# A change to a kernel

A Trainium2 kernel in Tile for eight cores. Each change is traced through the code before it is run; then its result is given, and at the end why.

## The inputs

From the reference program:

~~~python
D_MODEL = 1024
BATCH = 1
SEQ = 512
DEPTH = 2
N_A_LAYERS = DEPTH // 2
N_B_LAYERS = DEPTH - N_A_LAYERS
GDN_HEADS = 8
GDN_DK = 128
GDN_DV = 128
D_QK = GDN_HEADS * GDN_DK
D_VA = GDN_HEADS * GDN_DV
GDN_CONV_CH = 2 * D_QK + D_VA
GDN_IN = 2 * D_QK + 2 * D_VA + 2 * GDN_HEADS
CONV_WIDTH = 4
CHUNK = 64
MLA_HEADS = 8
Q_LORA = 512
KV_LORA = 256
D_NOPE = 128
D_ROPE = 64
D_V = 128
ROPE_THETA = 10000.0
Q_BLOCK = 128
N_EXPERTS = 64
TOP_K = 8
N_GROUPS = 8
TOPK_GROUPS = 4
D_EXPERT = 256
D_SHARED = 256
ROUTED_SCALE = 2.5
EXPERT_BLOCK = 128
DN_ALPHA = (2 * DEPTH) ** 0.25
DN_BETA = (8 * DEPTH) ** -0.25
EPS = 1e-6
LN_EPS = 1e-5
F32 = jnp.float32
kernel_name = 'yoco_gdn_mla_moe_deepnorm'
~~~

The reference program's inputs, by name, type and shape, before any split over the cores:

~~~text
x: bfloat16 [1, 512, 1024]
a_w_in: bfloat16 [1, 1024, 4112]
a_conv_w: bfloat16 [1, 4, 3072]
a_A_log: bfloat16 [1, 8]
a_dt_bias: bfloat16 [1, 8]
a_onorm_w: bfloat16 [1, 128]
a_w_out: bfloat16 [1, 1024, 1024]
b_w_dq: bfloat16 [1, 1024, 512]
b_qnorm_w: bfloat16 [1, 512]
b_w_uq: bfloat16 [1, 512, 1536]
b_w_o: bfloat16 [1, 1024, 1024]
kv_w_dkv: bfloat16 [1024, 320]
kv_norm_w: bfloat16 [256]
kv_w_ukv: bfloat16 [256, 2048]
ln1_g: bfloat16 [2, 1024]
ln1_b: bfloat16 [2, 1024]
ln2_g: bfloat16 [2, 1024]
ln2_b: bfloat16 [2, 1024]
moe_w_router: bfloat16 [2, 1024, 64]
moe_router_bias: bfloat16 [2, 64]
moe_w_gate: bfloat16 [2, 64, 1024, 256]
moe_w_up: bfloat16 [2, 64, 1024, 256]
moe_w_down: bfloat16 [2, 64, 256, 1024]
moe_ws_gate: bfloat16 [2, 1024, 256]
moe_ws_up: bfloat16 [2, 1024, 256]
moe_ws_down: bfloat16 [2, 256, 1024]
~~~

## The kernel

This version passes the check below. Parts that the changes do not touch are left out, as marked.

~~~python
import ml_dtypes
import numpy as np
from concourse import mybir
import concourse.bass as bass
from concourse.kernels.custom_comms.mesh import (
    tile_mesh_allgather_device,
    tile_mesh_alltoall_device,
)
AXES = ("core_a", "core_b", "hbm")
GROUPS = [list(range(8))]
DT = mybir.dt
BF, F16, F32 = DT.bfloat16, DT.float16, DT.float32
Alu = mybir.AluOpType
AF = mybir.ActivationFunctionType
AX = mybir.AxisListType
ALPHA = 4.0 ** 0.25
EPS = 1e-6
LN_EPS = 1e-5
NEG = -1e30
NBUF = 6
CAP = 128
MAXP = 4
def input_shard_spec():
    return {
        "a_A_log": (None, AXES),
        "a_dt_bias": (None, AXES),
        "b_w_uq": (None, None, AXES),
        "kv_w_ukv": (None, AXES),
        "moe_w_gate": (None, AXES, None, None),
        "moe_w_up": (None, AXES, None, None),
        "moe_w_down": (None, AXES, None, None),
    }
def _mask_pack():
    p = np.arange(128)
    j, i = p[:, None], p[None, :]
    m_eq = np.where(i >= j, 0.0, NEG)
    m_el = np.where(i > j, 0.0, NEG)
    m_ca = np.concatenate([np.zeros((128, 384)), np.where(i <= j, 0.0, NEG)], 1)
    lv = []
    for l in range(7):
        b = 1 << l
        lv.append(-((j // (2 * b) == i // (2 * b)) & ((j // b) % 2 == 0) & ((i // b) % 2 == 1)).astype(np.float32))
    sel = [np.repeat((p % 8 == n)[:, None].astype(np.float32), 128, 1) for n in range(8)]
    return np.concatenate([m_eq, m_el, m_ca] + lv + sel, 1).astype(ml_dtypes.bfloat16)
def _parity_pack():
    p, r = np.arange(128)[:, None], np.arange(8)[None, :]
    return np.where(p // 64 == r % 2, 2.5, 0.0).astype(np.float32)
def _rope_pack():
    inv = 1.0 / (10000.0 ** (np.arange(0, 64, 2, dtype=np.float32) / 64))
    ang = (np.arange(512, dtype=np.float32)[:, None] * inv[None, :]).astype(np.float32)
    cos, sin = np.cos(ang).T, np.sin(ang).T
    return np.concatenate([cos, cos, -sin, sin], 0).astype(np.float32)
def kernel(tc, ins, outs):
    nc = tc.nc
    V, S, G, T, D = nc.vector, nc.scalar, nc.gpsimd, nc.tensor, nc.sync
# ... lines 56 to 58 left out
    def bc(ap, shape):
        return ap.to_broadcast(shape)
    def wview(t):
        return t.rearrange("(k p) c -> p k c", p=128)
    with tc.sbuf_pool(name="main", bufs=1) as pool, tc.psum_pool(name="ps", bufs=4) as psum:
        uid = [0]
        SYNC = mybir.DependencyInfo(mybir.DependencyClass.Sync, mybir.DependencyReason.DATA)
        def load(out, in_, after=None, **kw):
            i = D.dma_start(out=out, in_=in_, **kw)
            if after is not None:
                tc.add_manual_dep(i.ins, after.ins.name, SYNC, reason="keep bulk loads off the exchanges")
            return i
        def sb(shape, dt, name):
            return pool.tile(shape, dt, name=name)
        one_tag = [False]
        def ps(shape=(128, 512), dt=F32, tag=None):
            uid[0] += 1
            tag = tag or ("ps" if one_tag[0] else ("ps", "pp", "pq", "pp")[uid[0] % 4])
            return psum.tile(list(shape), dt, name="ps%d" % uid[0], tag=tag, bufs=4 if tag == "pp" else 2)
        S.preload_act_table_set("natural_log_exp_and_others")
        x_tok = pool.tile([128, 4, 1024], BF, name="x_tok", tag="xa")
        w_in = wview(ins["a_w_in"][0])
        wab = sb([128, 8, 2], BF, "w_ab")
        for a in range(4):
            D.dma_start(out=x_tok[:, a, :], in_=ins["x"][0, a * 128:(a + 1) * 128, :])
        wq = pool.tile([128, 8, 4, 128], BF, name="w_in_qkvz", tag="yr")
        def load_w(n):
            D.dma_start(out=wq[:, :, n, :], in_=w_in[:, :, bass.ds(pid_d * 128 + n * 1024, 128)])
# ... lines 87 to 89 left out
        sc2 = sb([128, 2], BF, "sc2")
        D.dma_start(out=sc2[:, 0:1], in_=ins["a_A_log"][0:1, 0:1].to_broadcast([128, 1]))
        D.dma_start(out=sc2[:, 1:2], in_=ins["a_dt_bias"][0:1, 0:1].to_broadcast([128, 1]))
        load_w(1)
        convw = sb([128, 3, 4], BF, "convw")
        cw = ins["a_conv_w"][0].rearrange("w c -> c w")
        for n in range(3):
            D.dma_start(out=convw[:, n, :], in_=cw[bass.ds(pid_d * 128 + n * 1024, 128), :],
# ... lines 98 to 101 left out
        load_w(2)
        load_w(3)
        parb = sb([128, 8], F32, "parb")
        D.dma_start(out=parb[:], in_=nc.inline_tensor(_parity_pack(), name="ppack")[:, :])
        parc = sb([128, 1], F32, "parc")
        V.tensor_copy(parc[:], parb[:, bass.ds(pid_v, 1)])
        onorm = sb([128, 128], BF, "onorm")
        D.dma_start(out=onorm[:], in_=ins["a_onorm_w"][0:1, :].to_broadcast([128, 128]))
        rope = sb([128, 512], F32, "rope")
        D.dma_start(out=rope[:], in_=nc.inline_tensor(_rope_pack(), name="rpack")[:, :])
        w_out = pool.tile([128, 8, 1024], BF, name="w_out", tag="wo")
        D.dma_start(out=w_out[:], in_=wview(ins["a_w_out"][0]))
        lnrow = sb([70, 128], BF, "lnrow")
        for n, nm in enumerate(["ln1_g", "ln1_b", "ln2_g", "ln2_b"]):
            D.dma_start(out=lnrow[n * 16:(n + 1) * 16, :], in_=ins[nm][:, :].rearrange("l (k p) -> (l k) p", p=128))
        D.dma_start(out=lnrow[64:68, :], in_=ins["b_qnorm_w"][0].rearrange("(k p) -> k p", p=128))
        D.dma_start(out=lnrow[68:70, :], in_=ins["kv_norm_w"].rearrange("(k p) -> k p", p=128))
        moe_w = [{}, {}]
        def load_shared(l, after=None):
            o = moe_w[l]
            o["router"] = pool.tile([128, 8, 64], BF, name="w_router%d" % l, tag="router")
            load(o["router"][:], wview(ins["moe_w_router"][l]), after)
            o["rbias"] = pool.tile([128, 64], BF, name="rbias%d" % l)
            load(o["rbias"][:], ins["moe_router_bias"][l:l + 1, :].to_broadcast([128, 64]), after)
            o["sg"] = pool.tile([128, 8, 256], BF, name="sg%d" % l, tag="sg")
            o["su"] = pool.tile([128, 8, 256], BF, name="su%d" % l, tag="su")
            o["sd"] = pool.tile([128, 2, 1024], BF, name="sd%d" % l, tag="sd")
            load(o["sg"][:], wview(ins["moe_ws_gate"][l]), after)
            load(o["su"][:], wview(ins["moe_ws_up"][l]), after)
            load(o["sd"][:], wview(ins["moe_ws_down"][l]), after)
        def load_experts(l, es, after=None):
            o = moe_w[l]
            for e in es:
                gu = pool.tile([128, 8, 512], BF, name="gu%d_%d" % (e, l), tag="wgu", bufs=NBUF)
                load(gu[:, :, 0:256], wview(ins["moe_w_gate"][l, e]), after)
                load(gu[:, :, 256:512], wview(ins["moe_w_up"][l, e]), after)
                wd = pool.tile([128, 2, 1024], BF, name="wd%d_%d" % (e, l), tag="wd", bufs=NBUF)
                load(wd[:], wview(ins["moe_w_down"][l, e]), after)
                o["gu", e] = gu
                o["d", e] = wd
        load_shared(0)
        w_uq = sb([128, 4, 192], BF, "w_uq")
        D.dma_start(out=w_uq[:], in_=wview(ins["b_w_uq"][0]))
        w_ukv = sb([128, 2, 256], BF, "w_ukv")
        D.dma_start(out=w_ukv[:], in_=wview(ins["kv_w_ukv"]))
        load_experts(0, range(3))
        dif = sb([128, 128], F32, "dif")
        G.iota(dif[:], pattern=[[1, 128]], base=0, channel_multiplier=-1, allow_small_or_imprecise_dtypes=True)
        idf_t = sb([128, 128], F32, "idf_t")
        id_bf = sb([128, 128], BF, "id_bf")
        V.tensor_scalar(id_bf[:], dif[:], 0.0, None, op0=Alu.is_equal)
        id_h = sb([128, 128], F16, "id_h")
        V.tensor_scalar(id_h[:], dif[:], 0.0, None, op0=Alu.is_equal)
        V.tensor_scalar(idf_t[:], dif[:], 0.0, None, op0=Alu.is_equal)
        triu_t = sb([128, 128], F32, "triu_t")
        V.tensor_scalar(triu_t[:], dif[:], 0.0, None, op0=Alu.is_ge)
        ones_t = sb([128, 128], F32, "ones_t")
        G.memset(ones_t[:], 1.0)
        idf, triu, onesf = idf_t[:], triu_t[:], ones_t[:]
        msk_bf = msk[:, 0:2, :]
        caus = msk[:, 2:6, :].rearrange("p a b -> p (a b)")
        lvm = msk[:, 6:13, :]
        sel8 = msk[:, 13:21, :]
        mean_h = sb([128, 128], F16, "mean_h")
        G.memset(mean_h[:], 1.0 / 1024)
        mean_bf = sb([128, 128], BF, "mean_bf")
        G.memset(mean_bf[:], 1.0 / 1024)
        one_bf = sb([128, 128], BF, "one_bf")
        G.memset(one_bf[:], 1.0)
        one_h = sb([128, 128], F16, "one_h")
        G.memset(one_h[:], 1.0)
        tri_h = sb([128, 128], F16, "tri_h")
        V.tensor_scalar(tri_h[:], dif[:], 0.0, None, op0=Alu.is_gt)
        iota1 = sb([128, 128], F16, "iota1")
        G.iota(iota1[:], pattern=[[1, 128]], base=1, channel_multiplier=0, allow_small_or_imprecise_dtypes=True)
        tokid = sb([128, 4], F16, "tokid")
        G.iota(tokid[:], pattern=[[128, 4]], base=128, channel_multiplier=1, allow_small_or_imprecise_dtypes=True)
# ... lines 179 to 182 left out
        xds = [nc.dram_tensor("xdram%d" % l, [640, 1024], F16) for l in range(2)]
        yds = [nc.dram_tensor("ydram%d" % l, [640, 1024], F16) for l in range(2)]
# ... lines 185 to 191 left out
        diag = sb([128, 3, 4, 128], BF, "diag")
        def zero_fill(l, after=None):
            load(xds[l][0:128, :], zer[:], after)
            for a in range(5):
                load(yds[l][a * 128:(a + 1) * 128, :], zer[:], after)
        stage = [tc.sbuf_pool(name="gdn", bufs=1)]
        cur = [stage[0].__enter__()]
        def sb(shape, dt, name):
            return cur[0].tile(shape, dt, name=name)
        def next_stage(nm):
            stage[0].__exit__(None, None, None)
            stage[0] = tc.sbuf_pool(name=nm, bufs=1)
            cur[0] = stage[0].__enter__()
        man = tc.manual_schedule(engines={mybir.EngineType.Activation, mybir.EngineType.PE})
        man.__enter__()
# ... lines 207 to 213 left out
        hT = pool.tile([128, 8, 64], F32, name="hT_x", tag="h", bufs=2)
        V.tensor_copy(hT[:], xT[:, :, bass.ds(pid_v * 64, 64)])
        def proj_mm(n, p, ks):
            for k in ks:
                T.matmul(p[:], lhsT=wq[:, k, n, :], rhs=xT[:, k, :], start=(k == 0), stop=(k == 7))
        def conv_in(n, p):
            for w in range(4):
                V.tensor_scalar(diag[:, n, w, :], id_bf[:], cwf[:, n, w:w + 1], None, op0=Alu.mult)
            pr = cur[0].tile([128, 516], F16, name="proj%d" % n, tag="proj", bufs=2)
            G.memset(pr[:, 0:3], 0.0)
            V.tensor_copy(pr[:, 3:515], p[:])
            return pr
        def conv(n, pr, tag=None):
            p2 = ps(tag=tag)
            for w in range(4):
                T.matmul(p2[:], lhsT=diag[:, n, w, :], rhs=pr[:, w:w + 512], start=(w == 0), stop=(w == 3))
            return p2
        def act_silu(n, p2):
            o = sb([128, 512], F16, "qkv%d" % n)
            S.activation(o[:], p2[:], AF.Silu)
            return o
# ... lines 235 to 239 left out
        y = sb([128, 2, 4], F32, "y_ab")
        V.tensor_scalar(y[:, 0, :], pab[:, :, 0], sc2f[:, 1:2], None, op0=Alu.add)
        V.tensor_scalar(y[:, 1, :], pab[:, :, 1], -1.0, None, op0=Alu.mult)
        ny = sb([128, 2, 4], F32, "ny")
# ... lines 244 to 250 left out
        sp = sb([128, 2, 4], F32, "sp")
        V.scalar_tensor_tensor(sp[:], y[:], 0.0, lse[:], op0=Alu.max, op1=Alu.add)
        gl = sb([128, 4], F32, "gl")
        V.tensor_scalar(gl[:], sp[:, 0, :], expA[:, 0:1], -1.0, op0=Alu.mult, op1=Alu.mult)
# ... lines 255 to 281 left out
        sqk = cur[0].tile([128, 512], BF, name="sqk", tag="sq")
# ... lines 283 to 289 left out
        CLR, CKD, CGL, CB = 0, 1, 2, 3
# ... lines 291 to 313 left out
        rn = cur[0].tile([128, 2, 512], F32, name="rn")
# ... lines 315 to 319 left out
        EL = sb([128, 512], F16, "EL")
        EQ = sb([128, 512], F16, "EQ")
        RQ = sb([128, 512], F16, "RQ")
# ... lines 323 to 331 left out
        LT = sb([128, 4, 128], F16, "LT")
# ... lines 333 to 340 left out
        ltall = pool.tile([128, 7, 4, 128], F16, name="ltall", tag="xa")
        lts = []
        def level_mask(l, eng):
            t = ltall[:, l]
            eng.tensor_tensor(t, LT[:], bc(lvm[:, l:l + 1, :], [128, 4, 128]), op=Alu.mult)
            lts.append(t)
# ... lines 347 to 355 left out
        def snap(dst, src, l, q, nm, eng):
            t = cur[0].tile([128, 2, 128], F16, name="%s_%d_%d" % (nm, l, q), tag="%s%d" % (nm, q), bufs=2)
            (S.copy if eng is S else eng.tensor_copy)(t[:], src[:])
            dst[q] = t
# ... lines 360 to 368 left out
        def fill(l):
            if l == 3:
                held["vc"] = conv(2, pr2, tag="pq")
            elif l == 1:
                for c in range(4):
                    cs = slice(c * 128, (c + 1) * 128)
                    T.transpose(hold("k", [128, 4, 128], F16)[:, c, :], kn[:, cs], id_h[:])
            elif l in (2, 4):
                for c in range(l - 2, l):
                    for k in range(8):
                        T.matmul(hold("z", [128, 4, 128])[:, c, :], lhsT=xT[:, k, c * 128:(c + 1) * 128], rhs=wq[:, k, 3, :],
                                 start=(k == 0), stop=(k == 7))
                if l == 4:
                    T.matmul(hold("nq")[:], lhsT=one_bf[:], rhs=sqq[:], start=True, stop=True)
            elif l == 5:
                for c in range(4):
                    cs = slice(c * 128, (c + 1) * 128)
                    T.transpose(hold("v", [128, 4, 128], F16)[:, c, :], vT[0][:, cs], id_h[:])
        def side_work(l):
            if l == 1:
                S.preload_act_table_set("silu_and_others")
                qT.append(act_silu(0, pqc))
                V.tensor_tensor(kw[:], hold("k")[:], eb(CLR), op=Alu.mult)
            elif l == 2:
                V.tensor_tensor(kd[:], hold("k")[:], eb(CKD), op=Alu.mult)
                V.tensor_tensor(sqq[:], qT[0][:], qT[0][:], op=Alu.mult)
            elif l == 3:
                vT.append(act_silu(2, held["vc"]))
            elif l == 4:
                S.activation(zs[:], hold("z")[:], AF.Silu)
                S.preload_act_table_set("natural_log_exp_and_others")
                S.activation(rn[:, 1, :], hold("nq")[:], AF.Ln, bias=epsc[:, 0:1])
                S.activation(rn16[:, 1, :], rn[:, 1, :], AF.Exp, scale=-0.5, bias=epsc[:, 3:4])
                G.tensor_tensor(zs[:], zs[:], bc(onorm[:].unsqueeze(1), [128, 4, 128]), op=Alu.mult)
            elif l == 5:
                V.tensor_tensor(qn_[:], qT[0][:], rn16[:, 1, :], op=Alu.mult)
                G.tensor_tensor(qg[:], qn_[:], RQ[:], op=Alu.mult)
                V.tensor_tensor(vb[:], hold("v")[:], eb(CB), op=Alu.mult)
            elif l == 6:
                for c in range(4):
                    cs = slice(c * 128, (c + 1) * 128)
                    T.matmul(hold("kq")[:, cs], lhsT=kn[:, cs], rhs=qn_[:, cs], start=True, stop=True)
                V.tensor_tensor(attnT[:], hold("kq")[:], EQ[:], op=Alu.mult)
        sqq = cur[0].tile([128, 512], BF, name="sqq", tag="sq")
        qT, vT = [], []
        zs = sb([128, 4, 128], F32, "zs")
        held = {}
        def hold(nm, shape=(128, 512), dt=F32):
            if nm not in held:
                held[nm] = ps(shape, dt, tag="pq")
            return held[nm]
        qn_ = sb([128, 512], F16, "qn_")
        qg = sb([128, 512], F16, "qg")
        kw = pool.tile([128, 4, 128], F16, name="kw", tag="hhi", bufs=2)
        kd = pool.tile([128, 4, 128], F16, name="kd", tag="hhi", bufs=2)
        vb = pool.tile([128, 4, 128], F16, name="vb", tag="hlo", bufs=2)
        attnT = pool.tile([128, 512], F16, name="attnT", tag="hlo", bufs=2)
        eb = lambda n: bc(ecol[:, n, :].unsqueeze(2), [128, 4, 128])
        for l in range(1, 7):
            M1 = [None, None]
            for q in range(2):
                pm = ps([128, 2, 128], tag="ps")
                for i in range(2):
                    T.matmul(pm[:, i, :], lhsT=lts[l][:, q * 2 + i, :], rhs=Tm[q][:, i, :], start=True, stop=True)
                snap(M1, pm, l, q, "M1", S if q and l not in (2, 5) else V)
            fill(l)
            for q in range(2):
# ... lines 436 to 449 left out
        lnpq = pool.tile([128, 70], F32, name="lnpq")
# ... lines 451 to 462 left out
        vn0 = cur[0].tile([128, 128], F16, name="vn0", tag="vn", bufs=2)
        V.tensor_copy(vn0[:], pu[:, 0, :])
        V.tensor_copy(u[:, 1:4, :], pu[:, 1:4, :])
        ogT = pool.tile([128, 512], F16, name="ogT", tag="oT")
# ... lines 467 to 471 left out
        def put_og(c):
            pT = ps([128, 128], F16)
            T.transpose(pT[:], og[:, c, :], id_h[:])
            S.copy(ogT[:, c * 128:(c + 1) * 128], pT[:])
        for c in range(4):
            cs = slice(c * 128, (c + 1) * 128)
            vn = vn0 if c == 0 else cur[0].tile([128, 128], F16, name="vn%d" % c, tag="vn", bufs=2)
# ... lines 479 to 489 left out
            if c < 3:
                S16n = cur[0].tile([128, 128], F16, name="S16_%d" % c, tag="S16_", bufs=2)
                S32n = cur[0].tile([128, 128], F32, name="S32_%d" % c, tag="S32_", bufs=2)
# ... lines 493 to 495 left out
                else:
                    V.scalar_tensor_tensor(S16n[:], S32[:], ecol[:, CGL, c:c + 1], pS[:], op0=Alu.mult, op1=Alu.add)
                    V.scalar_tensor_tensor(S32n[:], S32[:], ecol[:, CGL, c:c + 1], pS[:], op0=Alu.mult, op1=Alu.add)
                S16, S32 = S16n, S32n
            S.activation(sq_j[:], po[:], AF.Square, accum_out=ssq[:, c:c + 1])
# ... lines 501 to 506 left out
        def exchange_heads(oT, nm):
            rec = pool.tile([128, 8, 64], F16, name="rec_" + nm, tag="rec")
            tile_mesh_alltoall_device(tc, rec[:], oT[:].rearrange("p (s t) -> p s t", s=8), "R p S t -> S p R t",
                                      replica_groups=GROUPS)
            return rec
        def out_proj(rec, w):
            p = ps([128, 8, 64])
            got = None
            for d in range(8):
                for h in range(8):
                    i_ = T.matmul(p[:, d, :], lhsT=w[:, h, d * 128:(d + 1) * 128], rhs=rec[:, h, :],
                                  start=(h == 0), stop=(h == 7))
                    got = got or i_
            return p, got
        def layer_norm(h_prev, p, which, l, nm):
            y32 = sb([128, 8, 64], F32, "y32" + nm)
            y16 = pool.tile([128, 8, 64], F16, name="y16" + nm, tag="oT")
            ysq = sb([128, 8, 64], BF, "ysq" + nm)
            st = ps([128, 2, 64])
            for q in range(2):
                hs = slice(q * 4, q * 4 + 4)
                V.scalar_tensor_tensor(y32[:, hs, :], h_prev[:, hs, :], ALPHA, p[:, hs, :], op0=Alu.mult, op1=Alu.add)
                V.tensor_copy(y16[:, hs, :], y32[:, hs, :])
                S.activation(ysq[:, hs, :], y32[:, hs, :], AF.Square)
            for d in range(8):
                T.matmul(st[:, 0, :], lhsT=mean_h[:], rhs=y16[:, d, :], start=(d == 0), stop=(d == 7))
            for d in range(8):
                T.matmul(st[:, 1, :], lhsT=mean_bf[:], rhs=ysq[:, d, :], start=(d == 0), stop=(d == 7))
            mu = sb([128, 64], F32, "mu" + nm)
            V.tensor_copy(mu[:], st[:, 0, :])
            m2 = sb([128, 64], F32, "m2" + nm)
            V.tensor_tensor(m2[:], mu[:], mu[:], op=Alu.mult)
            var = sb([128, 64], F32, "var" + nm)
            V.tensor_tensor(var[:], st[:, 1, :], m2[:], op=Alu.subtract)
            V.tensor_tensor(y32[:], y32[:], bc(mu[:].unsqueeze(1), [128, 8, 64]), op=Alu.subtract)
            rs = sb([128, 64], F32, "rs" + nm)
            S.activation(rs[:], var[:], AF.Ln, bias=epsc[:, 1:2])
            S.activation(rs[:], rs[:], AF.Exp, scale=-0.5)
            h = pool.tile([128, 8, 64], F32, name="h" + nm, tag="h", bufs=2)
            hi = pool.tile([128, 8, 64], F16, name="hhi" + nm, tag="hhi", bufs=2)
            lo = pool.tile([128, 8, 64], F16, name="hlo" + nm, tag="hlo", bufs=2)
            for q in range(2):
                hs = slice(q * 4, q * 4 + 4)
                V.tensor_tensor(y32[:, hs, :], y32[:, hs, :], bc(rs[:].unsqueeze(1), [128, 4, 64]), op=Alu.mult)
                for d in range(q * 4, q * 4 + 4):
                    g_, b_ = lnp[:, 2 * which, l, d:d + 1], lnp[:, 2 * which + 1, l, d:d + 1]
                    if d % 2 == 0:
                        S.activation(h[:, d, :], y32[:, d, :], AF.Identity, scale=g_, bias=b_)
                    else:
                        V.tensor_scalar(h[:, d, :], y32[:, d, :], g_, b_, op0=Alu.mult, op1=Alu.add)
                V.tensor_copy(hi[:, hs, :], h[:, hs, :])
                V.tensor_tensor(lo[:, hs, :], h[:, hs, :], hi[:, hs, :], op=Alu.subtract)
            return h, hi, lo
        def moe(l, h, hi, lo):
            W = moe_w[l]
            nm = "m%d" % l
            got_x = []
            pxs = ps([64, 8, 128], F16)
            for d in range(8):
# ... lines 566 to 581 left out
            S.preload_act_table_set("silu_and_others")
            V.tensor_scalar(sc[:], sc[:], 1.0, None, op0=Alu.add)
            V.reciprocal(sc[:], sc[:])
            bi = sb([128, 64], F32, "bi" + nm)
            V.tensor_tensor(bi[:], sc[:], W["rbias"][:], op=Alu.add)
            m8 = sb([128, 8, 8], F32, "m8" + nm)
            for g in range(8):
                V.max(m8[:, g, :], bi[:, g * 8:(g + 1) * 8])
            gs = sb([128, 8], F32, "gs" + nm)
            V.tensor_tensor(gs[:], m8[:, :, 0], m8[:, :, 1], op=Alu.add)
            gm = sb([128, 8], F32, "gm" + nm)
            V.max(gm[:], gs[:])
# ... lines 594 to 596 left out
            V.scalar_tensor_tensor(mb[:], bc(gk[:].unsqueeze(2), [128, 8, 8]), 1e30, bi[:].rearrange("p (g e) -> p g e", g=8),
                                   op0=Alu.mult, op1=Alu.add)
            t8 = sb([128, 8], F32, "t8" + nm)
            V.max(t8[:], mb[:].rearrange("p g e -> p (g e)"))
            wt = sb([128, 64], F32, "wt" + nm)
            ws = sb([128, 1], F32, "ws" + nm)
            V.scalar_tensor_tensor(wt[:], mb[:].rearrange("p g e -> p (g e)"), t8[:, 7:8], sc[:], op0=Alu.is_ge, op1=Alu.mult,
                                   accum_out=ws[:])
            V.tensor_scalar(ws[:], ws[:], 1e-20, None, op0=Alu.add)
            V.reciprocal(ws[:], ws[:])
            gate = sb([128, 64], F16, "gate" + nm)
            V.tensor_scalar(gate[:], wt[:], ws[:, 0:1], parc[:, 0:1], op0=Alu.mult, op1=Alu.mult)
            grec = sb([128, 8, 8], F16, "grec" + nm)
            tile_mesh_alltoall_device(tc, grec[:], gate[:].rearrange("p (s e) -> p s e", s=8), "R p S e -> S p R e",
                                      replica_groups=GROUPS)
            pgu = ps([128, 4, 64])
            for m in range(4):
                w = W["sg"] if m < 2 else W["su"]
                for d in range(8):
                    T.matmul(pgu[:, m, :], lhsT=w[:, d, (m % 2) * 128:(m % 2 + 1) * 128], rhs=hi[:, d, :],
                             start=(d == 0), stop=(d == 7))
            sgl = sb([128, 2, 64], F32, "sgl" + nm)
            S.activation(sgl[:], pgu[:, 0:2, :], AF.Silu)
            hs = sb([128, 2, 64], F16, "hs" + nm)
            V.tensor_tensor(hs[:], sgl[:], pgu[:, 2:4, :], op=Alu.mult)
            psh = ps([128, 8, 64])
            for d in range(8):
                for m in range(2):
                    T.matmul(psh[:, d, :], lhsT=W["sd"][:, m, d * 128:(d + 1) * 128], rhs=hs[:, m, :],
                             start=(m == 0), stop=(m == 1))
            res = sb([128, 8, 64], F32, "res" + nm)
            V.scalar_tensor_tensor(res[:], psh[:], 1.0 / ALPHA, h[:], op0=Alu.mult, op1=Alu.add)
            tg = sb([128, 4, 8, 2], F16, "tg" + nm)
            G.tensor_copy(tg[:, :, :, 0], bc(tokid[:].unsqueeze(2), [128, 4, 8]))
            g4 = grec[:].rearrange("p (c two) e -> p c two e", two=2)
            V.tensor_tensor(tg[:, :, :, 1], g4[:, :, 0, :], g4[:, :, 1, :], op=Alu.add)
            sel = sb([128, 4, 8], F16, "sel" + nm)
            V.tensor_scalar(sel[:], tg[:, :, :, 1], 0.0, None, op0=Alu.is_gt)
            ppos = ps([128, 4, 8])
            T.matmul(ppos[:], lhsT=tri_h[:], rhs=sel[:], start=True, stop=False)
            for c in range(3):
                T.matmul(ppos[:, c + 1:4, :], lhsT=one_h[:], rhs=bc(sel[:, c:c + 1, :], [128, 3 - c, 8]),
                         start=False, stop=(c == 2))
            posm = sb([128, 4, 8], F32, "posm" + nm)
            V.scalar_tensor_tensor(posm[:], ppos[:], 1.0, sel[:], op0=Alu.add, op1=Alu.mult)
            idx = sb([128, 8], DT.int32, "idx" + nm)
            wsl = sb([128, 8], F32, "wsl" + nm)
            pix = ps([128, 8, 2])
            def gather(pm, e_pm, e, px, ix, ws_, tgc, suffix):
                P = cur[0].tile([128, 4, 128], F16, name="P%s%s" % (suffix, nm), tag="P", bufs=2)
                for c in range(4):
                    V.tensor_scalar(P[:, c, :], iota1[:], pm[:, c, e_pm], None, op0=Alu.is_equal)
                for c in range(4):
                    T.matmul(px, lhsT=P[:, c, :], rhs=tgc(c), start=(c == 0), stop=(c == 3))
                V.tensor_scalar(ix, px[:, 0:1], prow[:, 0:1], None, op0=Alu.max)
                V.tensor_copy(ws_, px[:, 1:2])
                xg = cur[0].tile([128, 1024], F16, name="xg%s%s" % (suffix, nm), tag="xg", bufs=4)
                G.indirect_dma_start(out=xg[:], out_offset=None, in_=xdram[:, :],
                                     in_offset=bass.IndirectOffsetOnAxis(ap=ix, axis=0))
                return xg
            def st_in(xg, suffix):
                pxt = ps([128, 8, 128], F16)
                for d in range(8):
                    got_x.append(T.transpose(pxt[:, d, :], xg[:, d * 128:(d + 1) * 128], id_h[:]))
                xt = cur[0].tile([128, 8, 128], F16, name="xt%s%s" % (suffix, nm), tag="xt", bufs=2)
                V.tensor_copy(xt[:, 0:4, :], pxt[:, 0:4, :])
                S.copy(xt[:, 4:8, :], pxt[:, 4:8, :])
                return xt
            def st_gu(xt, gu, ws_, suffix):
                p = ps()
                for d in range(8):
                    T.matmul(p[:], lhsT=xt[:, d, :], rhs=gu[:, d, :], start=(d == 0), stop=(d == 7))
                sl = cur[0].tile([128, 256], F32, name="sl%s%s" % (suffix, nm), tag="sl", bufs=2)
                S.activation(sl[:], p[:, 0:256], AF.Silu)
                hu = cur[0].tile([128, 256], F16, name="hu%s%s" % (suffix, nm), tag="hu", bufs=2)
                V.scalar_tensor_tensor(hu[:], sl[:], ws_, p[:, 256:512], op0=Alu.mult, op1=Alu.mult)
                return hu
            def st_t(hu, suffix):
                p = ps([128, 2, 128], F16)
                for m in range(2):
                    T.transpose(p[:, m, :], hu[:, m * 128:(m + 1) * 128], id_h[:])
                ht = cur[0].tile([128, 2, 128], F16, name="ht%s%s" % (suffix, nm), tag="ht", bufs=2)
                V.tensor_copy(ht[:], p[:])
                return ht
            def st_dn(ht, wd, ix, suffix):
                Y = cur[0].tile([128, 1024], F16, name="Y%s%s" % (suffix, nm), tag="Y", bufs=2)
                for hh in range(2):
                    p = ps()
                    for m in range(2):
                        T.matmul(p[:], lhsT=ht[:, m, :], rhs=wd[:, m, hh * 512:(hh + 1) * 512],
                                 start=(m == 0), stop=(m == 1))
                    (S.copy if hh else V.tensor_copy)(Y[:, hh * 512:(hh + 1) * 512], p[:])
                G.indirect_dma_start(out=ydram[:, :], out_offset=bass.IndirectOffsetOnAxis(ap=ix, axis=0),
                                     in_=Y[:], in_offset=None, compute_op=Alu.add)
            Xg = [gather(posm, slice(e, e + 1), e, pix[:, e, :], idx[:, e:e + 1], wsl[:, e:e + 1],
                         lambda c, e=e: tg[:, c, e, :], "%d" % e) for e in range(4)]
            def more(e):
                Xg.append(gather(posm, slice(e, e + 1), e, pix[:, e, :], idx[:, e:e + 1], wsl[:, e:e + 1],
                                 lambda c, e=e: tg[:, c, e, :], "%d" % e))
            xt = {0: st_in(Xg[0], "0")}
            load_experts(l, range(4, 5), got_x[0])
            hu, ht = {}, {}
            for e in range(9):
                if e < 8:
                    hu[e] = st_gu(xt[e], W["gu", e], wsl[:, e:e + 1], "%d" % e)
                if e > 0:
                    ht[e - 1] = st_t(hu[e - 1], "%d" % (e - 1))
                if e + 1 < 8:
                    xt[e + 1] = st_in(Xg[e + 1], "%d" % (e + 1))
                    if e < 3:
                        load_experts(l, range(e + 5, e + 6), got_x[-1])
                    elif e == 4 and l == 0:
                        load_latent(got_x[-1])
                        load_shared(1, got_x[-1])
                if e > 0:
                    st_dn(ht[e - 1], W["d", e - 1], idx[:, e - 1:e], "%d" % (e - 1))
                if e + 4 < 8:
                    more(e + 4)
            pcnt = ps([128, 8])
            for c in range(4):
                T.matmul(pcnt[0:1, :], lhsT=one_h[:, 0:1], rhs=sel[:, c, :], start=(c == 0), stop=(c == 3))
            npass = sb([1, 9], F32, "npass" + nm)
            V.tensor_scalar(npass[:, 0:8], pcnt[0:1, :], float(CAP), None, op0=Alu.is_gt)
            for k in range(2, MAXP):
                V.scalar_tensor_tensor(npass[:, 0:8], pcnt[0:1, :], float(CAP * k), npass[:, 0:8],
                                       op0=Alu.is_gt, op1=Alu.add)
            V.reduce_max(npass[:, 8:9], npass[:, 0:8], axis=AX.X)
            npi = sb([1, 9], DT.int32, "npi" + nm)
            V.tensor_copy(npi[:], npass[:])
            most = nc.values_load(npi[0:1, 8:9], min_val=0, max_val=MAXP - 1)
            with tc.If(most > 0):
                for e in range(8):
                    n_e = nc.values_load(npi[0:1, e:e + 1], min_val=0, max_val=MAXP - 1)
                    with tc.For_i(0, n_e, 1):
                        V.tensor_scalar(posm[:, :, e], posm[:, :, e], -float(CAP), None, op0=Alu.add)
                        sfx = "f%d" % e
                        load_experts(l, [e])
                        pixf = ps([128, 2])
                        idxf = cur[0].tile([128, 1], DT.int32, name="idx%s%s" % (sfx, nm), tag="idxf")
                        wsf = cur[0].tile([128, 1], F32, name="wsl%s%s" % (sfx, nm), tag="wslf")
                        xg = gather(posm, slice(e, e + 1), e, pixf[:], idxf[:], wsf[:],
                                    lambda c, e=e: tg[:, c, e, :], sfx)
                        st_dn(st_t(st_gu(st_in(xg, sfx), W["gu", e], wsf[:], sfx), sfx), W["d", e], idxf[:], sfx)
            S.preload_act_table_set("natural_log_exp_and_others")
            yrec = pool.tile([64, 8, 1024], F16, name="yrec" + nm, tag="xa")
            tile_mesh_alltoall_device(tc, yrec[:], ydram[128:640, :], "R (S p) f -> S p R f", replica_groups=GROUPS)
            pr = ps([128, 8, 64])
            first = []
            for d in range(8):
                for r in range(8):
                    first.append(T.matmul(pr[:, d, :], lhsT=yrec[:, r, d * 128:(d + 1) * 128], rhs=id_h[0:64, 0:64],
                             start=(r == 0), stop=(r == 7)))
            return res, pr, first[0]
        lat_w = []
        def load_latent(after):
            w_dqkv = pool.tile([128, 8, 832], BF, name="w_dqkv", tag="wo")
            load(w_dqkv[:, :, 0:512], wview(ins["b_w_dq"][0]), after)
            load(w_dqkv[:, :, 512:832], wview(ins["kv_w_dkv"]), after)
            lat_w.append(w_dqkv)
        def ln_after_moe(l, h, hi, lo, nm):
            res, pr, first = moe(l, h, hi, lo)
            return layer_norm(res, pr, 1, l, nm) + (first,)
        rec0 = exchange_heads(ogT, "a")
        next_stage("moe0")
        p0, got_a = out_proj(rec0, w_out)
        zero_fill(0, got_a)
        load_experts(0, range(3, 4), got_a)
        h1, h1h, h1l = layer_norm(hT, p0, 0, 0, "a")
        h2, h2h, h2l, got_y = ln_after_moe(0, h1, h1h, h1l, "b")
        load_experts(1, range(2), got_y)
        next_stage("mla")
        man.__exit__(None, None, None)
        man = tc.manual_schedule(engines={mybir.EngineType.Activation, mybir.EngineType.PE})
        man.__enter__()
        w_dq, w_dkv = lat_w[0][:, :, 0:512], lat_w[0][:, :, 512:832]
        lat = [sb([128, 7, 64], F16, "lat%d" % i) for i in range(2)]
        pc = ps([128, 6, 64])
        pkr = ps([64, 2, 64])
        for m in range(6):
            for si, src in enumerate((h2h, h2l)):
                for d in range(8):
                    lw = w_dq[:, d, m * 128:(m + 1) * 128] if m < 4 else w_dkv[:, d, (m - 4) * 128:(m - 3) * 128]
                    T.matmul(pc[:, m, :], lhsT=lw, rhs=src[:, d, :], start=(si == 0 and d == 0), stop=(si == 1 and d == 7))
        for sw in range(2):
            for half in range(2):
                sh = half ^ sw
                for si, src in enumerate((h2h, h2l)):
                    for d in range(8):
                        T.matmul(pkr[half * 32:(half + 1) * 32, sw, :], lhsT=w_dkv[:, d, 256 + sh * 32:256 + sh * 32 + 32],
                                 rhs=src[:, d, :], start=(si == 0 and d == 0), stop=(si == 1 and d == 7),
                                 tile_position=(0, half * 32))
        rloc = sb([128, 64], F32, "rloc")
        G.tensor_copy(rloc[:], rope[:, bass.ds(pid_g * 64, 64)])
        rsin = sb([64, 64], F32, "rsin")
        G.tensor_copy(rsin[:], rloc[64:128, :])
        wsw = sb([128, 4, 128], BF, "wsw")
        G.tensor_copy(wsw[:, :, 0:64], w_uq[:, :, 128:192])
        G.tensor_copy(wsw[:, :, 64:96], w_uq[:, :, 160:192])
        G.tensor_copy(wsw[:, :, 96:128], w_uq[:, :, 128:160])
        lsq = sb([128, 6, 64], BF, "lsq")
# ... lines 797 to 811 left out
        kr2 = sb([64, 64], F32, "kr2")
        G.tensor_tensor(kr2[:], kr1[:, 0, :], kr1[:, 1, :], op=Alu.add)
        krl = sb([64, 64], F16, "krl")
        G.tensor_copy(lat[0][0:64, 6, :], kr2[:])
        G.tensor_copy(lat[0][64:128, 6, :], kr2[:])
        G.tensor_tensor(krl[:], kr2[:], lat[0][0:64, 6, :], op=Alu.subtract)
        G.tensor_copy(lat[1][0:64, 6, :], krl[:])
        G.tensor_copy(lat[1][64:128, 6, :], krl[:])
        V.tensor_tensor(lc[:, 0:4, :], lc[:, 0:4, :], bc(lrs[:, 0:1, :], [128, 4, 64]), op=Alu.mult)
        V.tensor_tensor(lc[:, 4:6, :], lc[:, 4:6, :], bc(lrs[:, 1:2, :], [128, 2, 64]), op=Alu.mult)
        S.copy(lat[0][:, 0:6, :], lc[:])
        lall = [pool.tile([128, 8, 7, 64], F16, name="lall%d" % i, tag=("xa", "yr")[i]) for i in range(2)]
        tile_mesh_allgather_device(tc, lall[0][:], lat[0][:], "R p k t -> S p R k t", replica_groups=GROUPS)
        V.tensor_tensor(lat[1][:, 0:6, :], lc[:], lat[0][:, 0:6, :], op=Alu.subtract)
        tile_mesh_allgather_device(tc, lall[1][:], lat[1][:], "R p k t -> S p R k t", replica_groups=GROUPS)
        pkn, pq, pqr = ps(), ps(), ps()
        got_lat = None
        for part in range(2):
            la = lall[part]
            for k in range(2):
                i_ = T.matmul(pkn[:], lhsT=w_ukv[:, k, 0:128], rhs=la[:, :, 4 + k, :], start=(part + k == 0), stop=(part + k == 2))
                got_lat = got_lat or i_
            for k in range(4):
                T.matmul(pq[:], lhsT=w_uq[:, k, 0:128], rhs=la[:, :, k, :], start=(part + k == 0), stop=(part + k == 4))
            for k in range(4):
                T.matmul(pqr[:], lhsT=wsw[:, k, :], rhs=la[:, :, k, :], start=(part + k == 0), stop=(part + k == 4))
            if part == 0:
                pvv = ps([128, 4, 128])
                for r in range(8):
                    po = 64 * (r % 2)
                    for k in range(2):
                        T.matmul(pvv[po:po + 64, r // 2, :], lhsT=la[:, r, 4 + k, :], rhs=w_ukv[:, k, 128:256],
                                 start=(k == 0), stop=(k == 1), tile_position=(0, po))
        zero_fill(1, got_lat)
        w_o = pool.tile([128, 8, 1024], BF, name="w_o", tag="wo")
        load(w_o[:], wview(ins["b_w_o"][0]), got_lat)
        qh = [[sb([128, 512], F16, "qh%d%d" % (a, b)) for b in range(2)] for a in range(2)]
        kh = [sb([128, 512], F16, "kh%d" % b) for b in range(2)]
        vtk = sb([128, 4, 128], F16, "vtk")
        S.copy(vtk[:], pvv[:])
        S.copy(kh[0][:], pkn[:])
        V.tensor_tensor(kh[1][:], pkn[:], kh[0][:], op=Alu.subtract)
        S.copy(qh[0][0][:], pq[:])
        V.tensor_tensor(qh[0][1][:], pq[:], qh[0][0][:], op=Alu.subtract)
        qr32 = sb([128, 512], F32, "qr32")
        V.tensor_tensor(qr32[:], pqr[:], rope[:], op=Alu.mult)
        S.copy(qh[1][0][:], qr32[:])
        V.tensor_tensor(qh[1][1][:], qr32[:], qh[1][0][:], op=Alu.subtract)
        khr = lambda part, b, nk: kh[b][:, 0:nk] if part == 0 else lall[b][:, 0:nk // 64, 6, :]
        oT = pool.tile([128, 512], F16, name="oT", tag="oT")
        SCALE = 192.0 ** -0.5
        sc_ps, pes, sms, pns = {}, {}, {}, {}
        blocks = (3, 2, 1, 0)
        for i in blocks:
            sc_ps[i] = ps()
        for i in blocks:
            T.matmul(sc_ps[i][:, 0:(i + 1) * 128], lhsT=id_bf[:], rhs=caus[:, (3 - i) * 128:512], start=True, stop=False)
        for part in range(2):
            for i in blocks:
                nk = (i + 1) * 128
                qs = slice(i * 128, (i + 1) * 128)
                for n, (a, b) in enumerate(((0, 0), (0, 1), (1, 0))):
                    T.matmul(sc_ps[i][:, 0:nk], lhsT=qh[part][a][:, qs], rhs=khr(part, b, nk), start=False,
                             stop=(part == 1 and n == 2))
        def soft_a(i):
            nk = (i + 1) * 128
            p = sc_ps[i]
# ... lines 879 to 881 left out
            pe = cur[0].tile([128, 512], F32, name="pe%d" % i, tag="pe", bufs=2)
# ... lines 883 to 885 left out
            pn = cur[0].tile([128, 512], F16, name="pn%d" % i, tag="pn", bufs=2)
            V.tensor_scalar(pn[:, 0:nk], pe[:, 0:nk], sm[:, 1:2], None, op0=Alu.mult)
            pns[i] = pn
        def soft_b(i):
            pt = ps([128, 4, 128], F16)
            for c in range(i + 1):
                T.transpose(pt[:, c, :], pns[i][:, c * 128:(c + 1) * 128], id_h[:])
            pTs = cur[0].tile([128, 4, 128], F16, name="pTs%d" % i, tag="pTs", bufs=2)
            S.copy(pTs[:, 0:i + 1, :], pt[:, 0:i + 1, :])
            pns[i] = pTs
        def soft_c(i):
            po = ps([128, 128])
            for c in range(i + 1):
                T.matmul(po[:], lhsT=vtk[:, c, :], rhs=pns[i][:, c, :], start=(c == 0), stop=(c == i))
            V.tensor_copy(oT[:, i * 128:(i + 1) * 128], po[:])
        soft_a(3)
        soft_a(2)
        soft_b(3)
        soft_a(1)
        soft_b(2)
        soft_c(3)
        soft_a(0)
        soft_b(1)
        soft_c(2)
        soft_b(0)
        soft_c(1)
        soft_c(0)
        man.__exit__(None, None, None)
        man = tc.manual_schedule(engines={mybir.EngineType.Activation})
        man.__enter__()
        rec1 = exchange_heads(oT, "b")
        next_stage("moe1")
        p1, got_o = out_proj(rec1, w_o)
        load_experts(1, range(2, 4), got_o)
        h3, h3h, h3l = layer_norm(h2, p1, 0, 1, "c")
        h4, _, _, _ = ln_after_moe(1, h3, h3h, h3l, "d")
        of = pool.tile([64, 1024], BF, name="of", tag="h", bufs=2)
        for hh in range(2):
            p = ps([64, 4, 128])
            for d in range(4):
                T.transpose(p[:, d, :], h4[:, hh * 4 + d, :], idf)
            (V.tensor_copy if hh else S.copy)(of[:, hh * 512:(hh + 1) * 512], p[:].rearrange("p a b -> p (a b)"))
        oall = pool.tile([64, 8, 1024], BF, name="oall", tag="xa")
        tile_mesh_allgather_device(tc, oall[:], of[:], "R p f -> S p R f", replica_groups=GROUPS)
        for hh in range(2):
            (D if hh else S).dma_start(out=outs[0][0].rearrange("(r p) f -> p r f", p=64)[:, hh * 4:hh * 4 + 4, :],
                                       in_=oall[:, hh * 4:hh * 4 + 4, :])
        man.__exit__(None, None, None)
        stage[0].__exit__(None, None, None)
~~~

## The check

Each version is built for the chip and then run in the instruction-level simulator with its race detector on. The run must end, and the outputs must be finite and agree with the reference within bounds. A version can fail by a data race, a semaphore race, a deadlock, NaN or inf, wrong values, a read of memory that it has not written, or a refusal by the build. The simulator fills memory that was never written with NaN and refuses most reads of bytes that still belong to an earlier tile. Tile gives a tile its slot at its first write; tiles of one tag take their slots in the order in which the code first writes them, while other ready work may be reordered; a deadlock over slots is found when the kernel is built.

## Change 1, to the kernel above

~~~diff
--- before.py
+++ after.py
@@ -129,22 +129,26 @@
             load(o["sg"][:], wview(ins["moe_ws_gate"][l]), after)
             load(o["su"][:], wview(ins["moe_ws_up"][l]), after)
             load(o["sd"][:], wview(ins["moe_ws_down"][l]), after)
+        def load_gu(l, e, after=None):
+            gu = pool.tile([128, 8, 512], BF, name="gu%d_%d" % (e, l), tag="wgu", bufs=NBUF)
+            load(gu[:, :, 0:256], wview(ins["moe_w_gate"][l, e]), after)
+            load(gu[:, :, 256:512], wview(ins["moe_w_up"][l, e]), after)
+            moe_w[l]["gu", e] = gu
+        def load_wd(l, e, after=None):
+            wd = pool.tile([128, 2, 1024], BF, name="wd%d_%d" % (e, l), tag="wd", bufs=NBUF)
+            load(wd[:], wview(ins["moe_w_down"][l, e]), after)
+            moe_w[l]["d", e] = wd
         def load_experts(l, es, after=None):
-            o = moe_w[l]
             for e in es:
-                gu = pool.tile([128, 8, 512], BF, name="gu%d_%d" % (e, l), tag="wgu", bufs=NBUF)
-                load(gu[:, :, 0:256], wview(ins["moe_w_gate"][l, e]), after)
-                load(gu[:, :, 256:512], wview(ins["moe_w_up"][l, e]), after)
-                wd = pool.tile([128, 2, 1024], BF, name="wd%d_%d" % (e, l), tag="wd", bufs=NBUF)
-                load(wd[:], wview(ins["moe_w_down"][l, e]), after)
-                o["gu", e] = gu
-                o["d", e] = wd
+                load_gu(l, e, after)
+                load_wd(l, e, after)
         load_shared(0)
         w_uq = sb([128, 4, 192], BF, "w_uq")
         D.dma_start(out=w_uq[:], in_=wview(ins["b_w_uq"][0]))
         w_ukv = sb([128, 2, 256], BF, "w_ukv")
         D.dma_start(out=w_ukv[:], in_=wview(ins["kv_w_ukv"]))
         load_experts(0, range(3))
+        load_gu(0, 3)
         dif = sb([128, 128], F32, "dif")
         G.iota(dif[:], pattern=[[1, 128]], base=0, channel_multiplier=-1, allow_small_or_imprecise_dtypes=True)
         idf_t = sb([128, 128], F32, "idf_t")
@@ -629,7 +633,8 @@
             tg = sb([128, 4, 8, 2], F16, "tg" + nm)
             G.tensor_copy(tg[:, :, :, 0], bc(tokid[:].unsqueeze(2), [128, 4, 8]))
             g4 = grec[:].rearrange("p (c two) e -> p c two e", two=2)
-            V.tensor_tensor(tg[:, :, :, 1], g4[:, :, 0, :], g4[:, :, 1, :], op=Alu.add)
+            got_g = V.tensor_tensor(tg[:, :, :, 1], g4[:, :, 0, :], g4[:, :, 1, :], op=Alu.add)
+            load_gu(l, 5, got_g)
             sel = sb([128, 4, 8], F16, "sel" + nm)
             V.tensor_scalar(sel[:], tg[:, :, :, 1], 0.0, None, op0=Alu.is_gt)
             ppos = ps([128, 4, 8])
@@ -679,7 +684,7 @@
                 V.tensor_copy(ht[:], p[:])
                 return ht
             def st_dn(ht, wd, ix, suffix):
-                Y = cur[0].tile([128, 1024], F16, name="Y%s%s" % (suffix, nm), tag="Y", bufs=2)
+                Y = cur[0].tile([128, 1024], F16, name="Y%s%s" % (suffix, nm), tag="Y", bufs=4)
                 for hh in range(2):
                     p = ps()
                     for m in range(2):
@@ -694,7 +699,7 @@
                 Xg.append(gather(posm, slice(e, e + 1), e, pix[:, e, :], idx[:, e:e + 1], wsl[:, e:e + 1],
                                  lambda c, e=e: tg[:, c, e, :], "%d" % e))
             xt = {0: st_in(Xg[0], "0")}
-            load_experts(l, range(4, 5), got_x[0])
+            load_wd(l, 5, got_x[0])
             hu, ht = {}, {}
             for e in range(9):
                 if e < 8:
@@ -703,11 +708,12 @@
                     ht[e - 1] = st_t(hu[e - 1], "%d" % (e - 1))
                 if e + 1 < 8:
                     xt[e + 1] = st_in(Xg[e + 1], "%d" % (e + 1))
-                    if e < 3:
-                        load_experts(l, range(e + 5, e + 6), got_x[-1])
+                    if e in (1, 2):
+                        load_experts(l, [e + 5], got_x[-1])
                     elif e == 4 and l == 0:
                         load_latent(got_x[-1])
-                        load_shared(1, got_x[-1])
+                    elif e == 5 and l == 0:
+                        load_experts(1, range(1), got_x[-1])
                 if e > 0:
                     st_dn(ht[e - 1], W["d", e - 1], idx[:, e - 1:e], "%d" % (e - 1))
                 if e + 4 < 8:
@@ -730,7 +736,11 @@
                     with tc.For_i(0, n_e, 1):
                         V.tensor_scalar(posm[:, :, e], posm[:, :, e], -float(CAP), None, op0=Alu.add)
                         sfx = "f%d" % e
-                        load_experts(l, [e])
+                        W["gu", e] = pool.tile([128, 8, 512], BF, name="gu%s_%d" % (sfx, l), tag="yr")
+                        load(W["gu", e][:, :, 0:256], wview(ins["moe_w_gate"][l, e]))
+                        load(W["gu", e][:, :, 256:512], wview(ins["moe_w_up"][l, e]))
+                        W["d", e] = pool.tile([128, 2, 1024], BF, name="wd%s_%d" % (sfx, l), tag="xa")
+                        load(W["d", e][:], wview(ins["moe_w_down"][l, e]))
                         pixf = ps([128, 2])
                         idxf = cur[0].tile([128, 1], DT.int32, name="idx%s%s" % (sfx, nm), tag="idxf")
                         wsf = cur[0].tile([128, 1], F32, name="wsl%s%s" % (sfx, nm), tag="wslf")
@@ -760,10 +770,12 @@
         next_stage("moe0")
         p0, got_a = out_proj(rec0, w_out)
         zero_fill(0, got_a)
-        load_experts(0, range(3, 4), got_a)
+        load_wd(0, 3, got_a)
+        load_experts(0, range(4, 5), got_a)
         h1, h1h, h1l = layer_norm(hT, p0, 0, 0, "a")
         h2, h2h, h2l, got_y = ln_after_moe(0, h1, h1h, h1l, "b")
-        load_experts(1, range(2), got_y)
+        load_shared(1, got_y)
+        load_experts(1, range(1, 2), got_y)
         next_stage("mla")
         man.__exit__(None, None, None)
         man = tc.manual_schedule(engines={mybir.EngineType.Activation, mybir.EngineType.PE})
@@ -845,6 +857,7 @@
         zero_fill(1, got_lat)
         w_o = pool.tile([128, 8, 1024], BF, name="w_o", tag="wo")
         load(w_o[:], wview(ins["b_w_o"][0]), got_lat)
+        load_experts(1, range(2, 3), got_lat)
         qh = [[sb([128, 512], F16, "qh%d%d" % (a, b)) for b in range(2)] for a in range(2)]
         kh = [sb([128, 512], F16, "kh%d" % b) for b in range(2)]
         vtk = sb([128, 4, 128], F16, "vtk")
@@ -916,7 +929,7 @@
         rec1 = exchange_heads(oT, "b")
         next_stage("moe1")
         p1, got_o = out_proj(rec1, w_o)
-        load_experts(1, range(2, 4), got_o)
+        load_experts(1, range(3, 5), got_o)
         h3, h3h, h3l = layer_norm(h2, p1, 0, 1, "c")
         h4, _, _, _ = ln_after_moe(1, h3, h3h, h3l, "d")
         of = pool.tile([64, 1024], BF, name="of", tag="h", bufs=2)
~~~

### Trace

1. Hunks in order.
 - `load_experts` is split into `load_gu` (tag "wgu", 6 slots) and `load_wd` (tag "wd", 6 slots), and `load_gu(0, 3)` is added at the start.
 - In `moe`, the add into `tg[:, :, :, 1]` is kept as `got_g`, and `load_gu(l, 5, got_g)` follows.
 - `Y` goes from bufs 2 to 4.
 - `load_experts(l, range(4, 5), got_x[0])` becomes `load_wd(l, 5, got_x[0])`.
 - The expert loop loads at e = 1, 2 only. At e = 5 of layer 0 it loads expert 0 of layer 1, and `load_shared(1)` leaves the loop.
 - The overflow loop loads into tags "yr" and "xa" instead of "wgu" and "wd".
 - After `out_proj`: down 3 and all of expert 4.
 - After layer 0's MoE: `load_shared(1, got_y)` and expert 1.
 - At `got_lat`: expert 2. At `got_o`: experts 3, 4.

2. Is every weight written, under its dictionary name, before its first read?
 - Layer 0 gate/up: 0, 1, 2 and 3 at the start, 4 at `got_a`, 5 at `got_g`, 6 at e=1, 7 at e=2.
 - Layer 0 down: 0, 1, 2 at the start, 3 and 4 at `got_a`, 5 at `got_x[0]`, 6 at e=1, 7 at e=2.
 - Layer 1: 0 at e=5 of layer 0, 1 at `got_y`, 2 at `got_lat`, 3 and 4 at `got_o`, then 5, 6, 7 as above.
 - `st_gu(xt[e], W["gu", e], ...)` for e=5, 6, 7 comes after the emission at `got_g`, e=1 and e=2. `W["d", 5]` is read at e=6. All sixteen pairs exist once and in time.

3. Does the "wgu" ring close on itself? First writes run g0..g7 of layer 0, then g0..g7 of layer 1.
 - The 7th tile (g6, emitted at e=1) takes g0's slot, whose reader `st_gu` ran at e=0. The 8th takes g1's, read earlier in e=1.
 - The 9th (layer 1 g0, emitted at e=5) takes g2's slot, read at e=2. Layer 1's g1 takes g3's, g2 takes g4's, g3 and g4 take g5's and g6's, and g5 takes g7's, all read in layer 0.
 - Layer 1's g6 takes the slot of its g0, read at e=0. No load waits on a reader that itself needs a later load.

4. The "wd" ring is one step tighter.
 - At e=1, `load_experts(l, [e + 5])` emits d6, the 7th tile, which needs d0's slot. d0 is read by `st_dn(ht[0], W["d", 0], ...)` later in the same trip. Can that reader be stuck behind the load?
 - It uses PE matmuls, V and S copies, and a G indirect DMA. None is on the sync queue, and none reads d6. The load waits; the reader proceeds.
 - At e=2, d7 waits similarly for d1. At e=5, layer 1's d0 takes d2's slot, read at e=3. Layer 1's d5 takes d7's, read at e=8 of layer 0. This closes for slots.

5. Can a manual dependency block the sync queue in a circle?
 - `got_g` is a V add fed by `grec`, the received gates. The load behind it has free slot six in layer 0. The exchange that makes `grec` precedes `got_g` and needs no expert weight.
 - `got_x[0]` is the first transpose of expert 0's gather, which needs `posm` and `xdram`; neither comes from the delayed expert loads.
 - `got_y` is a matmul after the `yrec` exchange. The work before it needs layer 0 weights only, all emitted earlier.
 - `got_lat` needs `w_ukv` and `lall`, and `got_o` needs `w_o`, emitted at `got_lat`. Every manual edge points backwards in the code, so these edges by themselves form no circle.

6. `load_shared(1, got_y)` rewrites the single slots "router", "sg", "su", "sd". Layer 0 reads `W["sg"]`, `W["su"]`, `W["sd"]` before its experts, and its router earlier still (lines partly left out). `moe_w[1]` is filled before `ln_after_moe(1, ...)` runs. The move is later than before, so reuse only gets looser.

7. Overflow path: do "yr" and "xa" hold something live?
 - Layer 0, "yr": `wq` is last read printed in `fill` (`rhs=wq[:, k, 3, :]`), in the first stage. "xa": `ltall` is read by the level matmuls there, and `yrec` is written only after the If.
 - Layer 1: `lall[0]` and `lall[1]` are last read through `khr` in the score matmuls, before `exchange_heads(oT, "b")`. `yrec` and then `oall` come later.
 - Sizes: gate/up is 8·512·2 = 8192 B, equal to `wq`'s 8·4·128·2. Down is 4096 B, below `yrec`'s 16384 B. Neither slot grows.

8. With one slot each, does a trip of the For_i overlap the next? The tile is written, used by `st_gu` or `st_dn`, and released within the body; the back edge has a full barrier. Expert e+1's tile follows expert e's loop. The names "guf0_0" and "wdf0_0" do not clash with "gu0_0" and "wd0_0". `W["gu", e]` and `W["d", e]` are reassigned before the calls that read them, and the straight-line reads are already issued. Removing the wgu/wd writes also keeps the overflow path clear of layer 1's expert 0, resident across the If; its own tile is still held for the next layer.

9. `Y` at four slots: more adds into `ydram` may have finished producing. The Trainium skill warns that accumulating DMAs on the same bytes lose updates unless each waits on the earlier one's semaphore. Was the slot reuse the ordering? With two slots, neighbours such as experts 0 and 1 already used different slots and share tokens, so reuse never ordered them. The ordering comes from Tile's write-after-write tracking on `ydram`, which covers the new distances 2 and 3 too.

10. Space: the stage pool grows by 2·1024·2 = 4096 B per partition in both MoE stages. The total depends on omitted tiles and cannot be formed exactly. Printed main tiles come to roughly 155 KB plus omitted ones, and a MoE stage to about 40 KB, against about 208 KiB usable by the Trainium skill. That leaves some room, not certainty.

11. Operands: the new loads are plain bf16 DMA copies into SBUF from sync, with shapes [128, 8, 256] and [128, 2, 1024] matching the views. `got_g` is an instruction handle used through `.ins`, as `got_x` is. No PSUM tile or engine operand changes.

12. Weighing: no certain fault is found. The riskiest new access is layer 1's expert 0 loaded at e=5 of layer 0, across the overflow If; it is closed by ring slots g2 and d2, freed at e=2 and e=3, and by the overflow's move to "yr" and "xa". The 4 KiB growth of `Y` is the remaining doubt. The forecast is that the version passes.

Verdict before the run: it passes the check (chance of passing: 84 in 100).

### Result

The version passed the check.

## Why change 1 passed

A near version deadlocked:

~~~text
concourse.bass_interp.DeadlockException: Deadlock detected!
Tile gu0_0_1647 (needed by I-1619, BassTileConditionalBlock from kernel.py::733) is waiting for a slot of tag 'wgu' of pool 'main' (bufs=6); only 1 of that tag's slots is held (by gu0_1_1487), but this control-flow block can't start until as many are free as its body uses.
If the tiles on a line above must be live at the same time, raise bufs= for their tag or give some of them another tag.
Core 0, ins I-2356, InstLoadActFuncSet from kernel.py::746 deadlocked waiting for instruction I-1619, BassTileConditionalBlock from kernel.py::733 to start in instruction I-2356
[cut]
~~~

From that version to this one:

~~~diff
--- before.py
+++ after.py
@@ -737,5 +737,9 @@
                         V.tensor_scalar(posm[:, :, e], posm[:, :, e], -float(CAP), None, op0=Alu.add)
                         sfx = "f%d" % e
-                        load_experts(l, [e])
+                        W["gu", e] = pool.tile([128, 8, 512], BF, name="gu%s_%d" % (sfx, l), tag="yr")
+                        load(W["gu", e][:, :, 0:256], wview(ins["moe_w_gate"][l, e]))
+                        load(W["gu", e][:, :, 256:512], wview(ins["moe_w_up"][l, e]))
+                        W["d", e] = pool.tile([128, 2, 1024], BF, name="wd%s_%d" % (sfx, l), tag="xa")
+                        load(W["d", e][:], wview(ins["moe_w_down"][l, e]))
                         pixf = ps([128, 2])
                         idxf = cur[0].tile([128, 1], DT.int32, name="idx%s%s" % (sfx, nm), tag="idxf")
~~~

The easiest break is the overflow block, `with tc.If(most > 0):`. This change emits `load_experts(1, range(1), got_x[-1])` at e == 5 of layer 0, ahead of that block. So a layer 1 tile, `gu0_1`, already holds a "wgu" slot when the block must start, and its reader comes only in layer 1's `st_gu`, after the block.

The rule comes from the message: a control-flow block "can't start until as many are free as its body uses". With `load_experts(l, [e])` in the body, the eight unrolled experts each take a "wgu" tile from a tag with bufs=6. The build of the near version stops there: `gu0_0` waits for a slot while only `gu0_1` holds one, and the later table load waits for the block to start. The message prints no count for the body, but with one of six slots held five are free and those are too few, so the body claims all six.

The two versions differ only in those body lines. Here the body takes `tag="yr"` and `tag="xa"`, so it asks nothing of "wgu" or "wd". Both tags are idle at that point: the printed uses of `wq` and `ltall`, or of `lall` in layer 1, lie earlier, and `yrec` comes after the block.

On a chip. No chip run of this version is shown, and a pass in the simulator leaves that open.

The trace in hindsight. The forecast was right. Steps 7 and 8 decided it: "yr" and "xa" are idle at the block, and step 8 notes the body keeps clear of layer 1's resident expert 0. Neither states the start rule that makes this necessary; step 12 names the same crossing and closes it with the move.

Step 2's lists of where each gate/up and down weight is loaded hold when recounted against the diff. Rings in steps 3 and 4 recount correctly, as do 8192, 4096 and 16384 bytes in step 7. 

The result settles the space doubt of step 10, whose totals rest on omitted tiles, and the `ydram` ordering of step 9 for the simulator; step 9's appeal to Tile's tracking cites no printed line. Step 6's router read is partly left out.

To carry over. When a load that outlives a Tile `If` block is hoisted above it, check which pool tags the block's body allocates: the block cannot start until enough slots of those tags are free, whether or not its branch is taken.
